# A change to a kernel

A Trainium2 kernel in raw Bass for eight cores. Each change is traced through the code before it is run; then its result is given, and at the end why.

## The reference

~~~python
import math
import jax, jax.numpy as jnp
from jax import lax
import numpy as np
D_MODEL = 1024
BATCH = 4
SEQ = 4096
DEPTH = 1
D_MIX = D_MODEL
W_A = D_MIX // 2
W_B = D_MIX - W_A
CHUNK = 128
HEADS_A = 8
DH_A = W_A // HEADS_A
SPATIAL_INIT_STD = 0.02
S5_GROUP = 16
S5_GROUPS = W_B // S5_GROUP
S5_STATE = 64
DT_MIN = 1e-3
DT_MAX = 1e-1
N_EXPERT_GROUPS = 4
EXPERTS_PER_GROUP = 8
TOP_K = 2
D_EXPERT = 256
PLE_DIM = 256
EPS = 1e-6
kernel_name = "hymba_gmlp_s5_hmoe_block"
def rmsnorm(x, g):
    xf = x.astype(jnp.float32)
    y = xf * lax.rsqrt(jnp.mean(xf * xf, axis=-1, keepdims=True) + EPS)
    return (y * g.astype(jnp.float32)).astype(x.dtype)
def gmlp_mixer(u, v, sgu_gain, w_s, b_s):
    bsz, seq, _ = u.shape
    u = jax.nn.gelu(u)
    v = rmsnorm(jax.nn.gelu(v), sgu_gain)
    v = v.reshape(bsz, seq // CHUNK, CHUNK, HEADS_A, DH_A)
    mask = jnp.tril(jnp.ones((CHUNK, CHUNK), dtype=v.dtype))
    z = jnp.einsum('hts,bcshd->bcthd', w_s * mask, v) + b_s.T[None, None, :, :, None]
    return u * z.reshape(bsz, seq, W_A)
def s5_mixer(s, a_re, a_im, log_dt, b_re, b_im, c_re, c_im, d_skip, w_glu, b_glu):
    dtype = s.dtype
    f32 = jnp.float32
    bsz, seq, _ = s.shape
    sf = s.astype(f32)
    lam = lax.complex(a_re.astype(f32), a_im.astype(f32))
    dt = jnp.exp(log_dt.astype(f32))[:, None]
    a_bar = jnp.exp(lam * dt)
    b_mat = lax.complex(b_re.astype(f32), b_im.astype(f32))
    b_bar = ((a_bar - 1.0) / lam)[..., None] * b_mat
    ug = sf.reshape(bsz, seq, S5_GROUPS, S5_GROUP).astype(jnp.complex64)
    bu = jnp.einsum('gpc,bsgc->bsgp', b_bar, ug)
    a_seq = jnp.broadcast_to(a_bar, bu.shape)
    def combine(left, right):
        a_l, b_l = left
        a_r, b_r = right
        return a_r * a_l, a_r * b_l + b_r
    _, states = lax.associative_scan(combine, (a_seq, bu), axis=1)
    c_mat = lax.complex(c_re.astype(f32), c_im.astype(f32))
    y = jnp.einsum('gcp,bsgp->bsgc', c_mat, states).real.reshape(bsz, seq, W_B)
    y = jax.nn.gelu(y + d_skip.astype(f32) * sf)
    gl = y @ w_glu.astype(f32) + b_glu.astype(f32)
    out = gl[..., :W_B] * jax.nn.sigmoid(gl[..., W_B:])
    return out.astype(dtype)
def hier_moe(xn, w_coarse, b_coarse, w_fine, b_fine, w_gate_e, w_up_e, w_down_e):
    bsz, seq, d = xn.shape
    n = bsz * seq
    xt = xn.reshape(n, d)
    xf = xt.astype(jnp.float32)
    pc = jax.nn.softmax(xf @ w_coarse.astype(jnp.float32) + b_coarse.astype(jnp.float32), axis=-1)
    g_sel = jnp.argmax(pc, axis=-1)
    p_g = jnp.max(pc, axis=-1)
    lf_all = jnp.einsum('nd,gde->nge', xf, w_fine.astype(jnp.float32)) + b_fine.astype(jnp.float32)
    lf = jnp.take_along_axis(lf_all, g_sel[:, None, None], axis=1)[:, 0]
    pf = jax.nn.softmax(lf, axis=-1)
    top_v, top_i = lax.top_k(pf, TOP_K)
    top_w = top_v / jnp.sum(top_v, axis=-1, keepdims=True) * p_g[:, None]
    comb_e = jnp.sum(jax.nn.one_hot(top_i, EXPERTS_PER_GROUP, dtype=jnp.float32) * top_w[..., None], axis=1)
    comb = (jax.nn.one_hot(g_sel, N_EXPERT_GROUPS, dtype=jnp.float32)[:, :, None] * comb_e[:, None, :]).astype(xt.dtype)
    y = jnp.zeros((n, d), dtype=xt.dtype)
    for g in range(N_EXPERT_GROUPS):
        h = jax.nn.silu(jnp.einsum('nd,edf->nef', xt, w_gate_e[g])) * jnp.einsum('nd,edf->nef', xt, w_up_e[g])
        y = y + jnp.einsum('nef,efd->nd', h * comb[:, g, :, None], w_down_e[g])
    return y.reshape(bsz, seq, d)
def setup_inputs(seed: int = 0) -> dict:
    key = jax.random.key(seed)
    ks = iter(jax.random.split(key, 40))
    L, D = DEPTH, D_MODEL
    G, P, C = S5_GROUPS, S5_STATE, S5_GROUP
    NG, EPG, F = N_EXPERT_GROUPS, EXPERTS_PER_GROUP, D_EXPERT
    nrm = lambda shape, std: jax.random.normal(next(ks), shape, jnp.float32) * std
    gain = lambda shape: 1.0 + nrm(shape, 0.02)
    n_idx = jnp.arange(P, dtype=jnp.float32)
    return {
        "x": nrm((BATCH, SEQ, D), 1.0),
        "p": nrm((L, BATCH, SEQ, PLE_DIM), 1.0),
        "norm1": gain((L, D)),
        "w_in": nrm((L, D, 2 * W_A + W_B), D ** -0.5),
        "sgu_norm": gain((L, W_A)),
        "w_spatial": nrm((L, HEADS_A, CHUNK, CHUNK), SPATIAL_INIT_STD),
        "b_spatial": gain((L, HEADS_A, CHUNK)),
        "a_re": -0.5 + nrm((L, G, P), 0.01),
        "a_im": math.pi * n_idx[None, None, :] + nrm((L, G, P), 0.01),
        "log_dt": jax.random.uniform(next(ks), (L, G), jnp.float32, math.log(DT_MIN), math.log(DT_MAX)),
        "b_re": nrm((L, G, P, C), (2 * C) ** -0.5),
        "b_im": nrm((L, G, P, C), (2 * C) ** -0.5),
        "c_re": nrm((L, G, C, P), (2 * P) ** -0.5),
        "c_im": nrm((L, G, C, P), (2 * P) ** -0.5),
        "d_skip": nrm((L, W_B), 1.0),
        "w_glu": nrm((L, W_B, 2 * W_B), W_B ** -0.5),
        "b_glu": nrm((L, 2 * W_B), 0.02),
        "out_norm_a": gain((L, W_A)),
        "out_norm_b": gain((L, W_B)),
        "w_out": nrm((L, D_MIX, D), D_MIX ** -0.5),
        "norm2": gain((L, D)),
        "w_coarse": nrm((L, D, NG), D ** -0.5),
        "b_coarse": nrm((L, NG), 0.01),
        "w_fine": nrm((L, NG, D, EPG), D ** -0.5),
        "b_fine": nrm((L, NG, EPG), 0.01),
        "w_gate_e": nrm((L, NG, EPG, D, F), D ** -0.5),
        "w_up_e": nrm((L, NG, EPG, D, F), D ** -0.5),
        "w_down_e": nrm((L, NG, EPG, F, D), F ** -0.5),
        "norm3": gain((L, D)),
        "w_ple_gate": nrm((L, D, D), D ** -0.5),
        "w_ple_proj": nrm((L, PLE_DIM, D), PLE_DIM ** -0.5),
        "final_norm": gain((D,)),
    }
def reference(x, p, norm1, w_in, sgu_norm, w_spatial, b_spatial, a_re, a_im, log_dt,
              b_re, b_im, c_re, c_im, d_skip, w_glu, b_glu, out_norm_a, out_norm_b,
              w_out, norm2, w_coarse, b_coarse, w_fine, b_fine, w_gate_e, w_up_e,
              w_down_e, norm3, w_ple_gate, w_ple_proj, final_norm):
    h = x
    for i in range(DEPTH):
        hn = rmsnorm(h, norm1[i])
        proj = hn @ w_in[i]
        u = proj[..., :W_A]
        v = proj[..., W_A:2 * W_A]
        s = proj[..., 2 * W_A:]
        o_a = gmlp_mixer(u, v, sgu_norm[i], w_spatial[i], b_spatial[i])
        o_b = s5_mixer(s, a_re[i], a_im[i], log_dt[i], b_re[i], b_im[i], c_re[i], c_im[i],
                       d_skip[i], w_glu[i], b_glu[i])
        mix = jnp.concatenate([rmsnorm(o_a, out_norm_a[i]), rmsnorm(o_b, out_norm_b[i])], axis=-1)
        h = h + mix @ w_out[i]
        h = h + hier_moe(rmsnorm(h, norm2[i]), w_coarse[i], b_coarse[i], w_fine[i], b_fine[i],
                         w_gate_e[i], w_up_e[i], w_down_e[i])
        gate = jax.nn.sigmoid(rmsnorm(h, norm3[i]) @ w_ple_gate[i])
        h = h + gate * (p[i] @ w_ple_proj[i])
    return rmsnorm(h, final_norm)
~~~

## The kernel

This version passes the check below. Parts that the changes do not touch are left out, as marked.

~~~python
import math
import numpy as np
import ml_dtypes
from contextlib import ExitStack
import concourse.bass as bass
import concourse.mybir as mybir
from concourse.bass_utils import run_bass_kernel_spmd
F32 = mybir.dt.float32
BF16 = mybir.dt.bfloat16
I32 = mybir.dt.int32
AF = mybir.ActivationFunctionType
ALU = mybir.AluOpType
SAME_ENG_WAIT = True
N_DMA_SEMS = 132
DMA_CLS = {"hw": (0, 12), "sw": (12, 8), "w0": (20, 8), "wl": (28, 8), "gat": (36, 8), "sct": (44, 8), "out": (52, 8), "xgat": (60, 2), "xsct": (62, 2), "xwl": (64, 2)}
for _e in range(32):
    DMA_CLS[f"xg{_e}"] = (68 + 2 * _e, 1)
    DMA_CLS[f"xs{_e}"] = (69 + 2 * _e, 1)
NO_HALO = False
NE = 32
NB = 10
NBB = 7
NCOL = 152
NTAIL = 24
BASE = 16512
TOP = 229344
WSZ = 128 * 6144
EPS = 1e-6
NTOK = 2048
GELU = AF.Gelu_apprx_tanh
def _is_psum_key(k):
    if isinstance(k, tuple):
        k = k[0]
    return isinstance(k, str) and k.startswith("ps")
class Op:
    __slots__ = ("eng", "fn", "deps", "signal", "seq", "is_dma", "slot", "target", "idx", "blk", "seg", "cls", "cost", "grp", "size")
KEYT = {}
class V:
    def __init__(self, ap, keys, t=None):
        self.ap = ap
        self.keys = tuple(keys) if isinstance(keys, (list, tuple)) else (keys,)
        self.t = t
    def __getitem__(self, idx):
        return V(self.ap[idx], self.keys, self.t)
    def rk(self, *keys):
        if self.t is not None:
            for k in keys:
                assert KEYT.setdefault(k, self.t) == self.t, k
        return V(self.ap, keys, self.t)
    def re(self, pattern, **kw):
        return V(self.ap.rearrange(pattern, **kw), self.keys, self.t)
    def bc(self, shape):
        return V(self.ap.broadcast_to(list(shape)), self.keys, self.t)
    def us(self, d):
        return V(self.ap.unsqueeze(d), self.keys, self.t)
def _n(x):
    n = 1
    for d in x.ap.shape[1:]:
        n *= d
    return n
class Mem:
    def __init__(self, lo, hi):
        self.cur = lo
        self.hi = hi
    def take(self, shape, dtype):
        n = 4 if dtype in (F32, I32) else 2
        for d in shape[1:]:
            n *= d
        off = self.cur
        self.cur = off + (n + 31) // 32 * 32
        assert self.cur <= self.hi, (shape, self.cur, self.hi)
        return off
class Prog:
# ... lines 74 to 76 left out
        self.es = ExitStack()
# ... lines 78 to 92 left out
    def claim(self, key, lo, hi):
        t = len(self.tiles)
        inherit = set()
        for old in self.tiles:
            if old["lo"] < hi and lo < old["hi"]:
                inherit |= old["ops"]
                old["live"] = False
        self.tiles.append({"lo": lo, "hi": hi, "ops": set(), "inherit": inherit, "live": True, "key": key})
        assert key not in KEYT, key
        KEYT[key] = t
        return t
    def tile(self, shape, dtype, key=None, es=None, track=True):
        self.uid += 1
        name = f"t{self.uid}"
        off = (es or self.mem).take(shape, dtype)
        n = 4 if dtype in (F32, I32) else 2
        for d in shape[1:]:
            n *= d
        t = self.nc.alloc_sbuf_tensor_at(name, list(shape), dtype, offset=off)
        key = key or name
        return V(t[:], key, self.claim(key, off, off + n) if track else None)
    def ptile(self, shape, dtype, key=None, es=None):
        self.uid += 1
        name = f"p{self.uid}"
        n = 4 if dtype in (F32, I32) else 2
        for d in shape[1:]:
            n *= d
        es = es or self.es
        t = es.enter_context(self.nc.psum_tensor(name, list(shape), dtype))
        at = self.pbank
        self.pbank += (n + 2047) // 2048
        def back():
            self.pbank = at
        es.callback(back)
        key = key or name
        lo = (1 << 24) + at * 2048
        return V(t[:], key, self.claim(key, lo, lo + (n + 2047) // 2048 * 2048))
    def _s(self, k):
        s = self.st.get(k)
        if s is None:
            s = self.st[k] = {"w": [], "r": [], "war": [], "pw": [], "pr": [], "blk": None}
            if k in KEYT:
                s["war"] = list(self.tiles[KEYT[k]]["inherit"])
        if self.blk != s["blk"]:
            if self.blk is not None:
                s["pw"] = list(set(s["pw"] + s["w"]))
                s["pr"] = list(set(s["pr"] + s["r"] + s["war"]))
            s["blk"] = self.blk
        return s
# ... lines 142 to 207 left out
    def barrier(self):
        deps = set(self.last.values()) | set(self.dmas_since_barrier)
        self.dmas_since_barrier = []
        for e in ("pe", "act", "dve", "pool", "sp"):
            self.add(e, None, extra_deps=deps)
        self.st = {k: v for k, v in self.st.items() if k in self.keep}
        for tl in self.tiles:
            tl["ops"] = set()
            tl["inherit"] = set()
        self.seg += 1
# ... lines 218 to 294 left out
    def emit(self, final_wait_keys=()):
# ... lines 296 to 298 left out
        def skip_same(dop, op):
            return dop.eng == op.eng and (not op.is_dma) and (dop.eng == "pe" or not SAME_ENG_WAIT)
# ... lines 301 to 340 left out
        sems = {e: self.es.enter_context(nc.semaphore(f"sem_{e}")) for e in engs}
        dsem = [self.es.enter_context(nc.semaphore(f"dsem{i}")) for i in range(N_DMA_SEMS)]
# ... lines 343 to 380 left out
            def note(op):
                nonlocal done_seq
                if op.is_dma:
                    done_dma[op.slot] = op.target
                elif op.signal:
                    done_seq = op.seq
# ... lines 387 to 421 left out
            def _(e):
                run("pe", e)
            @block.scalar
            def _(e):
                run("act", e)
            @block.vector
            def _(e):
                run("dve", e)
            @block.gpsimd
            def _(e):
                for most in (NTOK - 1, 2 * NTOK - 1):
                    self.bounds[most] = e.alloc_register(f"bound{most}")
                    e.reg_mov(self.bounds[most], most)
                run("pool", e)
            @block.sync
            def _(e):
                run("sp", e)
        self.es.close()
    def _rw(self, out, ins, pw):
        reads = []
        for x in ins:
            if isinstance(x, V):
                reads.extend(x.keys)
        if pw:
            return dict(reads=reads, pwrites=list(out.keys))
        return dict(reads=reads, writes=list(out.keys))
    @staticmethod
    def _c(eng, n, k):
        if eng == "dve":
            return int(65 + max(110, k * n))
        if eng == "act":
            return int(210 + 0.83 * n)
        return int(300 + 2.2 * n) if n > 1 else 450
    @staticmethod
    def _a(x):
        return x.ap if isinstance(x, V) else x
    def tt(self, out, a, b, op, eng="dve", pw=False):
        self.add(eng, lambda e: e.tensor_tensor(out=out.ap, in0=a.ap, in1=b.ap, op=op), cost=self._c(eng, _n(out), 1.14), **self._rw(out, (a, b), pw))
    def ts(self, out, a, s1, op0, s2=None, op1=None, eng="dve", pw=False):
        kw = {}
        if op1 is not None:
            kw["op1"] = op1
        self.add(eng, lambda e: e.tensor_scalar(out=out.ap, in0=a.ap, scalar1=self._a(s1), scalar2=self._a(s2), op0=op0, **kw),
                 cost=self._c(eng, _n(out), 0.6) if eng == "dve" else 300, **self._rw(out, (a, s1, s2), pw))
    def stt(self, out, a, s, b, op0, op1, pw=False):
        self.add("dve", lambda e: e.scalar_tensor_tensor(out=out.ap, in0=a.ap, scalar=self._a(s), in1=b.ap, op0=op0, op1=op1),
                 cost=self._c("dve", _n(out), 1.2), **self._rw(out, (a, s, b), pw))
    def actf(self, out, a, func, scale=None, bias=None, accum=None, pw=False):
        kw = {}
        if scale is not None:
            kw["scale"] = self._a(scale)
        if bias is not None:
            kw["bias"] = self._a(bias)
        rw = self._rw(out, (a, scale, bias), pw)
        if accum is not None:
            kw["accum_out"] = accum.ap
            rw.setdefault("writes", [])
            rw["writes"] = list(rw["writes"]) + list(accum.keys)
        self.add("act", lambda e: e.activation(out=out.ap, in_=a.ap, func=func, **kw), cost=self._c("act", _n(out), 1) + (190 if accum is not None else 0), **rw)
    def cp(self, out, a, eng="dve", pw=False):
        if eng == "act":
            self.add("act", lambda e: e.copy(out=out.ap, in_=a.ap), cost=self._c("act", _n(out), 1), **self._rw(out, (a,), pw))
        else:
            self.add(eng, lambda e: e.tensor_copy(out=out.ap, in_=a.ap), cost=self._c(eng, _n(out), 0.8), **self._rw(out, (a,), pw))
    def mm(self, out, lhsT, rhs, start, stop):
        if start:
            self.grp += 1
            self.mmg = self.grp
        self.add("pe", lambda e: e.matmul(out.ap, lhsT=lhsT.ap, rhs=rhs.ap, start=start, stop=stop),
                 reads=list(lhsT.keys) + list(rhs.keys), pwrites=list(out.keys), grp=self.mmg, cost=(120 + _n(rhs)) if lhsT.ap.dtype == F32 else 30 + int(0.42 * _n(rhs)))
    def tr(self, out, a, ident):
        self.add("pe", lambda e: e.transpose(out=out.ap, in_=a.ap, identity=ident.ap),
                 reads=list(a.keys) + list(ident.keys), pwrites=list(out.keys), cost=260 if a.ap.dtype == F32 else 100)
    def scan(self, out, d0, d1, init):
        self.add("dve", lambda e: e.tensor_tensor_scan(out=out.ap, data0=d0.ap, data1=d1.ap, initial=self._a(init),
                                                        op0=ALU.mult, op1=ALU.add),
                 cost=int(65 + 4.1 * _n(out)), **self._rw(out, (d0, d1, init), True))
    def recip(self, out, a):
        self.add("dve", lambda e: e.reciprocal(out=out.ap, in_=a.ap), **self._rw(out, (a,), False))
    def dma(self, out, a, q="sp", pw=False, cls=None, **kw):
        oap = self._a(out)
        iap = self._a(a)
        rd = list(a.keys) if isinstance(a, V) else []
        wk = list(out.keys) if isinstance(out, V) else ["OUT"]
        which = dict(pwrites=wk) if (pw or not isinstance(out, V)) else dict(writes=wk)
        size = 4
        for d in oap.shape:
            size *= d
        self.add(q, lambda e: e.dma_start(out=oap, in_=iap, **kw), reads=rd, is_dma=True, cls=cls, size=size, cost=(1000 if q == "pool" else 400), **which)
    def gather(self, out, table, idx, most, cls="gat"):
        self.add("pool", lambda e: e.indirect_dma_start(out=out.ap, out_offset=None, in_=table.ap,
                                                        in_offset=bass.IndirectOffsetOnAxis(ap=idx.ap, axis=0),
                                                        bounds_check=self.bounds[most], oob_is_err=False),
                 reads=list(table.keys) + list(idx.keys), writes=list(out.keys), is_dma=True, cls=cls)
    def scatter(self, table, idx, a, most, cls="sct"):
        self.add("pool", lambda e: e.indirect_dma_start(out=table.ap, out_offset=bass.IndirectOffsetOnAxis(ap=idx.ap, axis=0),
                                                        in_=a.ap, in_offset=None, bounds_check=self.bounds[most], oob_is_err=False),
                 reads=list(a.keys) + list(idx.keys), pwrites=list(table.keys), is_dma=True, cls=cls)
def pipeline(nt, stages, t0=0):
    ns = len(stages)
    for step in range(nt - t0 + ns - 1):
        for s_ in reversed(range(ns)):
            t = t0 + step - s_
            if t0 <= t < nt:
                stages[s_](t)
def build_program(nc):
    KEYT.clear()
    P = Prog(nc)
    P.sched = {0, 2}
    I = {}
    def din(name, shape, dt=F32):
        I[name] = nc.dram_tensor(name, list(shape), dt, kind="ExternalInput").ap()
# ... lines 534 to 544 left out
    out_d = nc.dram_tensor("out", [NTOK, 1024], F32, kind="ExternalOutput").ap()
    xnd = V(nc.dram_tensor("xnd", [NTOK, 1024], BF16, kind="Internal").ap(), "xnd")
    hd = nc.dram_tensor("hd", [NTOK, 1024], F32, kind="Internal").ap()
    yd = V(nc.dram_tensor("yd", [2 * NTOK, 1024], F32, kind="Internal").ap(), "yd")
    P.mem = Mem(BASE, TOP)
    ident = P.tile([128, 128], F32, "ident")
    identb = P.tile([128, 128], BF16, "identb")
    P.dma(ident, I["ident"])
    P.cp(identb, ident)
    GOFF = P.mem.cur
    gbc = [None]
    P.mem.cur = GOFF + 4096
    HLO = P.mem.cur + 32
    es_t = Mem(HLO, TOP)
    wts = P.tile([128, 2, 16], F32, "wts", es=es_t)
    gidx = P.tile([128, NCOL], I32, "gidx", es=es_t)
    sidx = P.tile([128, NCOL], I32, "sidx", es=es_t)
    fl = P.tile([1, 32], I32, "fl", es=es_t)
    tfl = P.tile([1, 1], I32, "tfl", es=es_t)
    tend = P.tile([128, 32], F32, "tend", es=es_t)
    pcol = P.tile([128, 1], F32, "pcol", es=es_t)
    tsrc = P.tile([1, 32], I32, "tsrc", es=es_t)
    for e_ in range(NE):
# ... lines 568 to 570 left out
    wrf = P.tile([128, 8, 36], F32, "wrf", es=es_t)
    HEND = es_t.cur
    def load_gain(row):
        gbc[0] = P.tile([128, 1024], F32, f"gbc_{row}", es=Mem(GOFF, TOP))
        P.dma(gbc[0], I["gvec"][row:row + 1, :].partition_broadcast(128).rearrange("p a n -> p (a n)"))
    nhalf = P.tile([128, 1], F32, "nhalf")
    P.add("dve", lambda e: e.memset(nhalf.ap, -0.5), writes=["nhalf"])
    def rstd_from_ss(ss, n, tmp, out):
        P.ts(tmp, ss, 1.0 / n, ALU.mult, s2=EPS, op1=ALU.add, eng="pool")
        P.tt(out, tmp, nhalf, ALU.pow, eng="pool")
    sq = P.tile([128, 1024], BF16, "sq", es=Mem(GOFF, GOFF + 4096))
    cst = P.tile([128, 384], F32, "cst", es=Mem(GOFF + 2048, GOFF + 4096))
    P.dma(cst, I["cst"])
    def rows(a, j):
        return a.rearrange("(c j) d -> j c d", j=16)[j]
    at = HEND
    def area(n):
        nonlocal at
        m = (at, at + n)
        at += n
        return m
    A_WG = area(8192); A_RT = area(24576); A_UH = area(16384); A_WV = area(16384); A_WK = area(23040)
    A_ST = area(22528); A_X = area(8192); A_UM = area(16384)
    A_ZB = area(16384); A_PT = area(16384); A_MT = area(16384); A_QT = area(16384); A_TP = (at, TOP)
    sm_ = Mem(*A_TP)
    logit = P.tile([128, 16, 36], F32, "logit", es=sm_)
    ssA = P.tile([128, 48], F32, "ssA", es=sm_); rsA = P.tile([128, 48], F32, "rsA", es=sm_)
    ssB = P.tile([128, 64], F32, "ssB", es=sm_); rsB = P.tile([128, 64], F32, "rsB", es=sm_)
    gT1 = P.tile([128, 8], F32, "gT1", es=sm_); gT2 = P.tile([128, 8], F32, "gT2", es=sm_); goT = P.tile([128, 8], F32, "goT", es=sm_)
    br_bc = P.tile([128, 36], F32, "br_bc", es=sm_)
    xin_r = P.tile([128, 16], F32, "xin_r", es=sm_); xin_i = P.tile([128, 16], F32, "xin_i", es=sm_)
    cr1 = P.tile([128, 4], F32, "cr1", es=sm_); cr2 = P.tile([128, 4], F32, "cr2", es=sm_)
    P.dma(gT1, I["gT"])
    st_ = Mem(*A_ST)
    xf = [P.tile([128, 1024], F32, f"xf{i}", es=st_) for i in range(3)]
    hx = [P.tile([128, 1024], BF16, f"hx{i}", es=st_) for i in range(3)]
    xTh = [P.tile([128, 8, 128], BF16, f"xTh{i}", es=st_) for i in range(2)]
    nxf = [0]
    def next_xf():
        nxf[0] += 1
        return xf[(nxf[0] - 1) % 3]
    def col(tile_, k):
        return tile_[:, k:k + 1].rk((tile_.keys[0], k))
    def mean_sq(src, n, ss_, rs_):
        P.actf(sq[:, 0:n], src, AF.Square, scale=n ** -0.5, accum=ss_)
        P.ts(ss_, ss_, EPS, ALU.add, eng="pool")
        P.tt(rs_, ss_, nhalf, ALU.pow, eng="pool")
    Wg = P.tile([128, 8, 512], BF16, "Wg", es=Mem(*A_WG))
# ... lines 619 to 625 left out
    Rr = P.tile([128, 16, 128], F32, "Rr", es=rt_); Ri = P.tile([128, 16, 128], F32, "Ri", es=rt_)
    T1 = P.tile([128, 4, 128], F32, "T1", es=rt_); T2 = P.tile([128, 4, 128], F32, "T2", es=rt_)
    TA = P.tile([128, 4, 128], F32, "TA", es=rt_); TB = P.tile([128, 4, 128], F32, "TB", es=rt_)
    QT = P.tile([128, 16, 2, 256], BF16, "QT", es=Mem(*A_QT))
    MT = P.tile([128, 32, 2, 128], BF16, "MT", es=Mem(*A_MT))
    PT = P.tile([128, 16, 2, 2, 128], BF16, "PT", es=Mem(*A_PT))
    Zb = Mem(*A_ZB)
    Zb2 = [P.tile([128, 32, 8, 16], BF16, f"Zb{i}", es=Zb) for i in range(2)]
    uh_ = Mem(*A_UH)
    Ub = [P.tile([128, 32, 128], BF16, f"Ub{i}", es=uh_) for i in range(2)]
    es_ps = ExitStack()
# ... lines 637 to 641 left out
    L = [bank(psL2, k) for k in range(2)]
    Z = [bank(psZ2, k) for k in range(2)]
    G = [bank(psG2, k) for k in range(2)]
    N = [bank(psN2, k) for k in range(2)]
    cnt = {"N": 0, "G": 0, "Z": 0, "x": 0}
    def nxt(name, lst):
        cnt[name] += 1
        return lst[(cnt[name] - 1) % len(lst)]
    sa_ = Mem(A_WV[0], A_WK[1]); sb_ = Mem(A_X[0], A_UM[1])
    smb = lambda shape, key=None, dt=F32: P.tile(shape, dt, key, es=sb_)
    S4 = (128, 8, 8, 16)
    PN = [P.tile(list(S4), F32, es=sa_) for _ in range(2)]
    PX = [P.tile(list(S4), F32, es=sa_) for _ in range(2)]
    QN = [P.tile(list(S4), F32, es=sa_) for _ in range(2)]
    QM = [P.tile(list(S4), F32, es=sa_) for _ in range(2)]
    ctd = [P.tile([128, 1024], F32, es=sb_) for _ in range(2)]
    ctp = P.tile([128, 1024], F32, es=sb_)
    dgt = [P.tile([128, 4, 128], F32, es=sa_) for _ in range(2)]
# ... lines 660 to 666 left out
    def view(t, shape):
        n = 1
        for d in shape[1:]:
            n *= d
        v = t[:, 0:n]
        if len(shape) == 3:
            return v.re("p (a b) -> p a b", a=shape[1])
        if len(shape) == 4:
            return v.re("p (a b c) -> p a b c", a=shape[1], b=shape[2])
        return v
    def newt(shape=(128, 16)):
        return smb(list(shape))
    def cmul(orr, oi, ar, ai, br_, bi_, shape, neg=False, split=False):
        eng = "pool" if split else "dve"
        t2 = view(ctd[0], shape); t4 = view(ctp if split else ctd[1], shape)
        P.tt(orr, ar, br_, ALU.mult, pw=True); P.tt(t2, ai, bi_, ALU.mult)
        P.tt(orr, orr, t2, ALU.subtract, pw=True)
        P.tt(oi, ar, bi_, ALU.mult, eng=eng, pw=True); P.tt(t4, ai, br_, ALU.mult, eng=eng)
        if neg:
            P.stt(oi, oi, -1.0, t4, ALU.mult, ALU.subtract, pw=True)
        else:
            P.tt(oi, oi, t4, ALU.add, eng=eng, pw=True)
    MAGIC = 12582912.0
# ... lines 690 to 713 left out
    def horner(coefs, u):
        acc = newt(); P.ts(acc, u, coefs[-1], ALU.mult)
        for c in reversed(coefs[1:-1]):
            P.stt(acc, acc, c, u, ALU.add, ALU.mult)
        return acc
# ... lines 719 to 758 left out
    rho = P.tile([128, 16], F32, "rho", es=sm_)
# ... lines 760 to 766 left out
    def par(part):
        return slice(part * 8, part * 8 + 8)
    for part in range(2):
# ... lines 770 to 811 left out
        QX = PX
# ... lines 813 to 815 left out
    def front_parts(src_of, q):
        xs_ = next_xf()
        P.dma(xs_, src_of)
        P.dma(hx[q % 3], src_of, q="pool")
        mean_sq(xs_, 1024, col(ssA, q), col(rsA, q))
    def front_t(q):
        n_ = nxt("N", N)
        for dc in range(8):
            P.tr(n_[:, dc * 128:(dc + 1) * 128], hx[q % 3][:, dc * 128:(dc + 1) * 128], identb)
        P.cp(xTh[q % 2].re("p a b -> p (a b)"), n_, eng=("dve" if q % 2 else "act"))
    def s_load(q):
        front_parts(rows(I["xprev"] if q < 16 else I["x"], q % 16), q)
    def s_p(q):
        z_ = nxt("Z", Z)
        for dc in range(8):
            P.mm(z_, xTh[q % 2][:, dc, :], Wg[:, dc, :], dc == 0, dc == 7)
        dst = Zb2[(q // 8) % 2][:, :, q % 8, :]
        zv = z_.re("p (g c) -> p g c", g=32)
        if q % 2:
            P.actf(dst, zv, AF.Copy, scale=col(rsA, q), pw=True)
        else:
            P.ts(dst, zv, col(rsA, q), ALU.mult, pw=True)
    def s_u(q):
        if q % 8 != 7:
            return
        hq = q // 8
        zb = Zb2[hq % 2]
        for g8 in range(4):
            n_ = nxt("N", N)
            for gl in range(8):
                P.tr(n_[:, gl * 128:(gl + 1) * 128], zb[:, g8 * 8 + gl].re("p i c -> p (i c)"), identb)
            P.cp(Ub[hq][:, g8 * 8:(g8 + 1) * 8, :].re("p a b -> p (a b)"), n_, eng=("dve" if g8 % 2 else "act"), pw=True)
    def level1(blk):
        main = blk == 1
# ... lines 850 to 882 left out
    Ub += [P.tile([128, 32, 128], BF16, f"Ub{2 + i}", es=um_) for i in range(2)]
    x_ = Mem(*A_X)
    Xr = P.tile([128, 16, 128], BF16, "Xr", es=x_); Xi = P.tile([128, 16, 128], BF16, "Xi", es=x_)
# ... lines 886 to 891 left out
    Wuv = P.tile([128, 8, 1024], BF16, "Wuv", es=Mem(*A_WV))
    for dc in range(8):
        w_ = next_xf()
        P.dma(w_, I["w_in"][dc * 128:(dc + 1) * 128, 0:1024])
        P.actf(Wuv[:, dc, :], w_, AF.Copy, scale=gT1[:, dc:dc + 1], pw=True)
    wk_ = Mem(*A_WK)
    wsTb = P.tile([128, 8, 128], BF16, "wsTb", es=wk_)
    maskS = P.tile([128, 128], F32, "maskS", es=wk_); P.dma(maskS, I["maskS"])
    bsp = P.tile([128, 512], F32, "bsp", es=wk_); P.dma(bsp, I["bsp"])
    sgu_bc = P.tile([128, 512], F32, "sgu_bc", es=wk_)
# ... lines 902 to 905 left out
    def ring(n, shape, dt, name, es):
        return [P.tile(shape, dt, f"{name}{i}", es=es) for i in range(n)]
    ug = ring(2, [128, 512], F32, "ug", wk_); vg = ring(2, [128, 512], F32, "vg", wk_); oa = ring(2, [128, 512], F32, "oa", wk_)
    vbf = ring(2, [128, 512], BF16, "vbf", wk_); oan = ring(2, [128, 512], BF16, "oan", wk_)
    mixTa = P.tile([128, 4, NTOK], BF16, "mixTa", es=Mem(*A_ZB))
    def g_load(t):
        front_parts(I["x"][t * 128:(t + 1) * 128, :], 32 + t)
    def g_t(t):
        front_t(32 + t)
    def g_uv(t):
        for which, dst in ((1, vg), (0, ug)):
            g_ = nxt("G", G)
            for dc in range(8):
                P.mm(g_, xTh[t % 2][:, dc, :], Wuv[:, dc, which * 512:(which + 1) * 512], dc == 0, dc == 7)
            P.actf(dst[t % 2], g_, GELU, scale=col(rsA, 32 + t))
        mean_sq(vg[t % 2], 512, col(ssB, t), col(rsB, t))
        P.stt(vbf[t % 2], vg[t % 2], col(rsB, t), sgu_bc, ALU.mult, ALU.mult)
    def g_mix(t):
        g_ = nxt("G", G)
        for hh in range(8):
            P.mm(g_[:, hh * 64:(hh + 1) * 64], wsTb[:, hh, :], vbf[t % 2][:, hh * 64:(hh + 1) * 64], True, True)
        P.tt(oa[t % 2], g_, bsp, ALU.add)
        P.tt(oa[t % 2], oa[t % 2], ug[t % 2], ALU.mult)
        mean_sq(oa[t % 2], 512, col(ssB, 16 + t), col(rsB, 16 + t))
        P.actf(oan[t % 2], oa[t % 2], AF.Copy, scale=col(rsB, 16 + t))
    def g_tr(t):
        n_ = nxt("N", N)
        for ct in range(4):
            P.tr(n_[:, ct * 128:(ct + 1) * 128], oan[t % 2][:, ct * 128:(ct + 1) * 128], identb)
        P.cp(mixTa[:, :, t * 128:(t + 1) * 128], n_[:, 0:512].re("p (a b) -> p a b", a=4), eng="dve", pw=True)
    gst = [g_load, nop1, g_t, g_uv, g_mix, g_tr]
    pipeline(16, gst)
# ... lines 938 to 940 left out
    yT = P.tile([128, 4, 16, 128], BF16, "yT", es=Mem(*A_UH))
    mixTb = P.tile([128, 16, 4, 128], BF16, "mixTb", es=Mem(*A_PT))
    Wglu = P.tile([128, 4, 1024], BF16, "Wglu", es=Mem(*A_WG))
    P.dma(Wglu, I["w_glu"].rearrange("(c p) f -> p c f", p=128), q="pool")
    b2 = Mem(o_.cur, A_RT[1])
    bg2 = P.tile([2, 1024], BF16, "bg2", es=b2); on2 = P.tile([2, 128], BF16, "on2", es=b2)
# ... lines 947 to 955 left out
    def yunit(u):
        ct, uu = u // 2, u % 2
        pb = L if u % 2 == 0 else Z
        for h in range(2):
            hp = slice(64 * h, 64 * h + 64)
            for q in range(2):
# ... lines 962 to 967 left out
                P.mm(o[:, 128:256], Ub[3][:, g, :], MT[:, g, 0, :], False, True)
            dst = ybf[ct % 2].re("p j (q h c) -> p h q j c", q=4, h=2)[:, h, 2 * uu:2 * uu + 2]
            P.actf(dst, pb[h].re("p (q j c) -> p q j c", q=2, j=16), GELU, pw=True)
    def ytr(ct):
        for j8 in range(2):
            n_ = nxt("N", N)
            for j in range(8):
                P.tr(n_[:, j * 128:(j + 1) * 128], ybf[ct % 2][:, j8 * 8 + j, :], identb)
            P.cp(yT[:, ct, j8 * 8:(j8 + 1) * 8].re("p j c -> p (j c)"), n_, eng=("dve" if j8 else "act"), pw=True)
    for ct in range(4):
        yunit(2 * ct)
# ... lines 979 to 982 left out
    def l_mm(j):
        pb = L if j % 2 == 0 else Z
        for hh in range(2):
            P.mm(pb[hh], on2, bg2[:, hh * 512:(hh + 1) * 512], True, False)
            for ct in range(4):
                P.mm(pb[hh], yT[:, ct, j, :], Wglu[:, ct, hh * 512:(hh + 1) * 512], False, ct == 3)
        P.actf(gs_[j % 2], pb[1], AF.Sigmoid)
        P.tt(ga[j % 2], pb[0], gs_[j % 2], ALU.mult)
        mean_sq(ga[j % 2], 512, col(ssB, 32 + j), col(rsB, 32 + j))
    def l_o(j):
        P.ts(obn[j % 4], ga[j % 2], col(rsB, 32 + j), ALU.mult)
    def l_t(j):
        if j % 2 == 0:
            return
        n_ = nxt("N", N)
        for jj in range(2):
            for ct in range(4):
                P.tr(n_[:, (jj * 4 + ct) * 128:(jj * 4 + ct + 1) * 128], obn[(j - 1 + jj) % 4][:, ct * 128:(ct + 1) * 128], identb)
        P.cp(mixTb[:, j - 1:j + 1].re("p j k c -> p (j k c)"), n_, eng="act", pw=True)
    pipeline(16, [l_mm, l_o, l_t])
    Wout = P.tile([128, 8, 1024], BF16, "Wout", es=Mem(*A_MT))
    P.dma(goT, I["goT"])
    for kk in range(8):
        w_ = next_xf()
        P.dma(w_, I["w_out"][kk * 128:(kk + 1) * 128, :])
        P.actf(Wout[:, kk, :], w_, AF.Copy, scale=goT[:, kk:kk + 1], pw=True)
    P.dma(gT2, I["gT2"])
    P.dma(br_bc, I["br"].partition_broadcast(128).rearrange("p a n -> p (a n)"))
    P.dma(wrf, I["wr"].rearrange("(c p) f -> p c f", p=128))
    P.tt(wrf, wrf, gT2.us(2).bc((128, 8, 36)), ALU.mult)
    RLO = HEND + NB * 12288
# ... lines 1014 to 1016 left out
    gain2 = P.tile([128, 1024], F32, "gain2", es=h2_)
# ... lines 1018 to 1020 left out
    def hdr(t):
        return V(rows(hd, t), ("hd", t))
    def t_load(t):
        xres[t] = next_xf()
        P.dma(xres[t], rows(I["x"], t))
    def t_mm(t):
        for hh in range(2):
            for kk in range(8):
                lhs = mTa[:, kk, t, :] if kk < 4 else mixTb[:, t, kk - 4, :]
                P.mm(Z[hh], lhs, Wout[:, kk, hh * 512:(hh + 1) * 512], kk == 0, kk == 7)
        P.tt(hst[t % 3], xres[t], psZ2.re("p a b -> p (a b)").rk(("psZx", 0), ("psZx", 1)), ALU.add)
        P.dma(hdr(t), hst[t % 3])
        mean_sq(hst[t % 3], 1024, col(ssB, 48 + t), col(rsB, 48 + t))
    def t_h(t):
        P.stt(xhi[t % 2], hst[t % 3], col(rsB, 48 + t), gain2, ALU.mult, ALU.mult)
        P.dma(V(rows(xnd.ap, t), "xnd"), xhi[t % 2], pw=True)
        for hh in range(2):
            for k_ in range(4):
                P.tr(L[hh][:, k_ * 128:(k_ + 1) * 128], hst[t % 3][:, (hh * 4 + k_) * 128:(hh * 4 + k_ + 1) * 128], ident)
            P.cp(hT[t % 2][:, hh * 4:(hh + 1) * 4, :].re("p a b -> p (a b)"), L[hh], eng="act", pw=True)
    def t_r(t):
        g_ = nxt("G", G)
        for dc in range(8):
            P.mm(g_[:, 0:36], hT[t % 2][:, dc, :], wrf[:, dc, :], dc == 0, dc == 7)
        P.stt(logit[:, t, :], g_[:, 0:36], col(rsB, 48 + t), br_bc, ALU.mult, ALU.add, pw=True)
    tst = [t_load, nop1, t_mm, t_h, t_r]
    pipeline(16, tst)
    es_ps.close()
    wring = P.tile([128, NB * 6144], BF16, "wring", es=Mem(HEND, TOP), track=False)
    P.keep = {("W", k) for k in range(NB)}
    for e_ in range(NB):
# ... lines 1052 to 1057 left out
    rt = lambda shape, dt=F32: P.tile(shape, dt, None, es=es_r)
    AXX = mybir.AxisListType.X
    def reduce_x(out, in_, op):
        P.add("dve", lambda e: e.tensor_reduce(out=out.ap, in_=in_.ap, axis=AXX, op=op),
              reads=list(in_.keys), writes=list(out.keys))
# ... lines 1063 to 1070 left out
    S4 = (128, 16, 4); S8 = (128, 16, 8)
    def onehot_max(src, desc, shape, mx):
        reduce_x(mx, src, ALU.max)
        ge = rt(list(shape)); P.tt(ge, src, mx.us(2).bc(shape), ALU.is_ge)
        P.tt(ge, ge, desc.us(1).bc(shape), ALU.mult)
        mk = rt([128, 16]); reduce_x(mk, ge, ALU.max)
        oh = rt(list(shape)); P.tt(oh, desc.us(1).bc(shape), mk.us(2).bc(shape), ALU.is_equal)
        return oh
# ... lines 1079 to 1081 left out
    ec = rt([128, 16, 4]); P.tt(ec, lc, mxc.us(2).bc(S4), ALU.subtract)
    P.actf(ec, ec, AF.Exp)
    sec = rt([128, 16]); reduce_x(sec, ec, ALU.add)
    pg = rt([128, 16]); P.recip(pg, sec)
    SGE = (128, 16, 4, 8)
    msk = rt(list(SGE)); P.tt(msk, logit[:, :, 4:36].re("p t (g e) -> p t g e", g=4), ohg.us(3).bc(SGE), ALU.mult)
# ... lines 1088 to 1092 left out
    q = rt([128, 16]); P.tt(q, m2, m1, ALU.subtract)
    P.actf(q, q, AF.Exp)
    M1 = rt(list(SGE)); P.tt(M1, ohg.us(3).bc(SGE), oh1.us(2).bc(SGE), ALU.mult)
    M2 = rt(list(SGE)); P.tt(M2, ohg.us(3).bc(SGE), oh2.us(2).bc(SGE), ALU.mult)
# ... lines 1097 to 1102 left out
    P.recip(w1d, w1d)
    P.tt(wts[:, 0, :], w1d, pg, ALU.mult, pw=True)
    P.tt(wts[:, 1, :], wts[:, 0, :], q, ALU.mult, pw=True)
    es_ps = ExitStack()
    psRank = P.ptile([128, 512], F32, "psRank", es=es_ps)
    psNe = P.ptile([128, 512], F32, "psNe", es=es_ps)
    psIdx = P.ptile([128, 512], F32, "psIdx", es=es_ps)
    P.mm(psNe[:, 0:32], onesb, cum[:, 15, :], True, True)
    P.mm(psRank, lneg, Mb.re("p t e -> p (t e)"), True, False)
    P.mm(psRank, onesb, cum.re("p t e -> p (t e)"), False, True)
    MAGIC2 = 12582912.0
    HB = 63.5 / 128
# ... lines 1115 to 1129 left out
    slot = rt([128, 2, 16])
    for k, Mk in enumerate((M1, M2)):
        Mf = Mk.re("p t g e -> p t (g e)")
        P.tt(Mf, Mf, slots, ALU.mult)
# ... lines 1134 to 1139 left out
    RH = [rt([128, 8, NCOL]) for _ in range(4)]
# ... lines 1141 to 1149 left out
            P.mm(psIdx[:, 0:NCOL], ol[:, jj, :], rh[:, jj, :], j == 0, j == 31)
    emp = rt([128, NCOL]); P.ts(emp, psIdx[:, 0:NCOL], 0.0, ALU.is_equal, s2=16384.0, op1=ALU.mult)
    row = rt([128, NCOL]); P.stt(row, psIdx[:, 0:NCOL], -1.0, emp, ALU.add, ALU.add)
    P.cp(sidx, row, eng="act")
    P.ts(emp, row, float(NTOK) - 0.5, ALU.is_gt, s2=-float(NTOK), op1=ALU.mult)
    P.tt(gidx, row, emp, ALU.add)
    P.barrier()
    es_ps.close()
    def ringm(n, shape, dt, name):
        return [P.tile(shape, dt, f"{name}{i}", es=es_m) for i in range(n)]
    gT3 = P.tile([128, 8], F32, "gT3", es=es_m); P.dma(gT3, I["gT3"])
    gbc2 = P.tile([128, 1024], F32, "gbc2", es=Mem(GOFF, GOFF + 4096))
    P.dma(gbc2, I["gvec"][3:4, :].partition_broadcast(128).rearrange("p a n -> p (a n)"))
    NXG = 4
    stg = ringm(3, [128, 2048], F32, "stg")
    xg = ringm(NXG, [128, 2, 1024], BF16, "xg")
    xgT = ringm(2, [128, 8, 256], BF16, "xgT")
    gsb = ringm(2, [128, 512], BF16, "gsb")
    heT = ringm(2, [128, 2, 256], BF16, "heT")
    ysb = ringm(4, [128, 1024], F32, "ysb")
    xgX = ringm(1, [128, 2, 1024], BF16, "xgX")[0]
    xgTX = ringm(1, [128, 8, 256], BF16, "xgTX")[0]
    heTX = ringm(1, [128, 2, 256], BF16, "heTX")[0]
    es_ps = ExitStack()
    psXg = [P.ptile([128, 8, 128], BF16, f"psXg{i}", es=es_ps) for i in range(2)]
    psG = P.ptile([128, 2, 256], F32, "psG", es=es_ps)
    psU = P.ptile([128, 2, 256], F32, "psU", es=es_ps)
    psY = [P.ptile([128, 512], F32, f"psY{i}", es=es_ps) for i in range(4)]
    for t_ in xg + [xgX]:
        P.add("pool", lambda e, t_=t_: e.memset(t_.ap, 0.0), writes=[(t_.keys[0], 0), (t_.keys[0], 1)])
    yn = [0]
    def half(t_, c):
        return t_[:, c, :].rk((t_.keys[0], c))
    def c_t(src, dst, nc_):
        for c in range(nc_):
            for dc in range(8):
                P.tr(psXg[c][:, dc, :], half(src, c)[:, dc * 128:(dc + 1) * 128], identb)
            P.cp(dst[:, :, c * 128:(c + 1) * 128], psXg[c], pw=True)
    def c_u(k, xT_, n=256):
        for a, ps in ((0, psG), (1, psU)):
            for ft in range(2):
                for dc in range(8):
                    c0 = k * 6144 + a * 2048 + dc * 256 + ft * 128
                    P.mm(ps[:, ft, 0:n], ring[:, c0:c0 + 128].rk(("W", k)), xT_[:, dc, 0:n], dc == 0, dc == 7)
    def c_g(dst, b, n=256):
        g_ = gsb[b].re("p (a n) -> p a n", a=2)[:, :, 0:n]
        P.actf(g_, psG[:, :, 0:n], AF.Silu)
        P.tt(dst[:, :, 0:n], g_, psU[:, :, 0:n], ALU.mult)
    def c_d(k, hT_, c, col, scls):
        w = ring[:, k * 6144 + 4096:(k + 1) * 6144].rk(("W", k))
        y_ = ysb[yn[0] % 4]
        yn[0] += 1
        for hh in range(2):
            for ft in range(2):
                c0 = ft * 1024 + hh * 512
                P.mm(psY[2 * c + hh], hT_[:, ft, c * 128:(c + 1) * 128], w[:, c0:c0 + 512], ft == 0, ft == 1)
            P.cp(y_[:, hh * 512:(hh + 1) * 512], psY[2 * c + hh], eng=("dve" if hh == 0 else "act"), pw=True)
        P.scatter(yd, sidx[:, col:col + 1], y_, 2 * NTOK - 1, cls=scls)
    def xgather(cols, blk, cls):
        P.blk = blk
        for c, col in enumerate(cols):
            P.gather(half(xgX, c), xnd, gidx[:, col:col + 1], NTOK - 1, cls=cls)
        P.blk = None
    def extra(cols, blk, k, scls):
        P.blk = blk
        n_ = len(cols)
        c_t(xgX, xgTX, n_)
        c_u(k, xgTX, 128 * n_)
        c_g(heTX, 0, 128 * n_)
        for c in range(n_):
            c_d(k, heTX, c, cols[c], scls)
        P.blk = None
    Wpg = ring[:, 12288:20480].re("p (c f) -> p c f", c=8).rk("Wpg")
    Wpp = ring[:, 20480:22528].re("p (c f) -> p c f", c=2).rk("Wpp")
    pieces = [(e_, j) for e_ in range(NB, NE) for j in range(3)]
    points = {}
    for n in range(len(pieces)):
        f_ = pieces[n][0]
        q_ = 1 + n * 80 // len(pieces)
        assert 3 * (f_ - NB) + 1 <= q_ <= 3 * (f_ - 2) + 1
        points.setdefault(q_, []).append(n)
    NW = len(pieces)
    for j in range(4):
        pieces.append((NE, j))
        points.setdefault(82 + 3 * j, []).append(NW + j)
    pieces.append((NE + 1, 0))
    points.setdefault(94, []).append(NW + 4)
    nst = [0]
    def stage_piece():
        n = nst[0]
        if n >= len(pieces):
            return
        nst[0] += 1
        e_, j = pieces[n]
        if e_ < NE:
            src = I["wall"][e_ * WSZ:(e_ + 1) * WSZ].rearrange("(p n) -> p n", p=128)[:, j * 2048:(j + 1) * 2048]
            P.dma(stg[n % 3], src, cls="wl")
            return
        w = I["w_pg"][j * 256:(j + 1) * 256, :] if e_ == NE else I["w_pp"]
        P.dma(stg[n % 3].re("p (c f) -> p c f", c=2), w.rearrange("(c p) f -> p c f", p=128), cls="wl")
    def cast_point(q_):
        for n in points.get(q_, []):
            e_, j = pieces[n]
            st = stg[n % 3]
            if e_ >= NE:
                for q in range(2):
                    if e_ == NE:
                        dst = Wpg[:, 2 * j + q, :].rk("Wpg", ("W", 2), ("W", 3))
                        sc_ = gT3[:, 2 * j + q:2 * j + q + 1]
                    else:
                        dst = Wpp[:, q, :].rk("Wpp", ("W", 3))
                        sc_ = None
                    src = st[:, q * 1024:(q + 1) * 1024]
                    if sc_ is None:
                        P.cp(dst, src, eng=("dve" if q == 0 else "act"), pw=True)
                    elif q == 0:
                        P.ts(dst, src, sc_, ALU.mult, pw=True)
                    else:
                        P.actf(dst, src, AF.Copy, scale=sc_, pw=True)
                stage_piece()
                continue
            c0 = (e_ % NB) * 6144 + j * 2048
            for q in range(2):
                P.cp(ring[:, c0 + q * 1024:c0 + (q + 1) * 1024].rk(("W", e_ % NB)), st[:, q * 1024:(q + 1) * 1024], eng=("dve" if q == 0 else "act"), pw=True)
            stage_piece()
    for _ in range(3):
        stage_piece()
    NH = 9
    hrow = []
    pst = []
    def c_early():
        es_h = Mem(HEND + 4 * 12288, HEND + 8 * 12288)
        hrow.extend(P.tile([128, 1024], F32, f"hrow{i}", es=es_h) for i in range(NH))
        pst.extend(P.tile([128, 256], F32, f"ptst{i}", es=es_h) for i in range(3))
        for t in range(NH):
            P.dma(hrow[t], hdr(t))
        for t in range(3):
            P.dma(pst[t], rows(I["p"], t))
    def m_w(e_):
        for c in range(2):
            P.gather(half(xg[e_ % NXG], c), xnd, gidx[:, 2 * e_ + c:2 * e_ + c + 1], NTOK - 1)
    def m_t(e_):
        c_t(xg[e_ % NXG], xgT[e_ % 2], 2)
    def m_u(e_):
        c_u(e_ % NB, xgT[e_ % 2])
    def m_g(e_):
        c_g(heT[e_ % 2], e_ % 2)
    def m_x(e_):
        xgather([64 + 2 * e_, 65 + 2 * e_], ("xa", e_), f"xg{e_}")
    def m_d(e_):
        for c in range(2):
            c_d(e_ % NB, heT[e_ % 2], c, 2 * e_ + c, "sct")
        extra([64 + 2 * e_, 65 + 2 * e_], ("x", e_), e_ % NB, f"xs{e_}")
        if e_ + 1 < NE:
            m_x(e_ + 1)
        if e_ == 28:
            c_early()
    nop = lambda i: None
    assert NE % NB == 2
    m_x(0)
    for st_ in range(NE + 6):
        for lag, fn_ in ((0, m_w), (5, m_g), (6, lambda e_: cast_point(3 * e_)), (6, m_d), (6, lambda e_: cast_point(3 * e_ + 1)), (3, m_t), (4, m_u), (6, lambda e_: cast_point(3 * e_ + 2))):
            if 0 <= st_ - lag < NE:
                fn_(st_ - lag)
    P.blk = "tail"
    tcol = P.tile([128, 1], F32, "tcol", es=es_m)
    tcolb = P.tile([128, 1], BF16, "tcolb", es=es_m)
    tcm = P.tile([128, 32], F32, "tcm", es=es_m)
    P.ts(tcm, tend, pcol, ALU.is_le)
    P.add("dve", lambda e: e.tensor_reduce(out=tcol.ap, in_=tcm.ap, axis=mybir.AxisListType.X, op=ALU.add),
          reads=list(tcm.keys), writes=list(tcol.keys))
    P.ts(tcolb, tcol, float(NE - 1), ALU.min)
    P.mm(psY[0][0:1, 0:32], tcolb, identb[:, 0:32], True, True)
    P.ts(tsrc, psY[0][0:1, 0:32], float(WSZ), ALU.mult)
    def tload(i):
        k = i % 2
        def fn(e):
            with e.register(f"tl{i}") as r:
                e.reg_load(r, tsrc.ap[0:1, i:i + 1])
                v = bass.RuntimeValue.of_register_unchecked(r, min_val=0, max_val=(NE - 1) * WSZ)
                ins = e.dma_start(out=ring.ap[:, k * 6144:(k + 1) * 6144], in_=I["wall"][bass.ds(v, WSZ)].rearrange("(p n) -> p n", p=128),
                                  max_dma_last_dim=8192)
                got = e.get_value_cache().lookup(v * 4)
                if got is not None:
                    e.free_register(got.val)
            return ins
# ... lines 1336 to 1340 left out
        P.blk = "tail"
    P.blk = None
    P.keep = {f"hrow{i}" for i in range(9)} | {f"ptst{i}" for i in range(3)}
    P.barrier()
    P.keep = set()
    es_ps.close()
    es_3 = Mem(HEND + 8 * 12288, TOP - 4096)
    def ring3(n, shape, dt, name):
        return [P.tile(shape, dt, f"{name}{i}", es=es_3) for i in range(n)]
# ... lines 1350 to 1353 left out
    sq3 = P.tile([128, 1024], BF16, "sq3", es=es_3)
# ... lines 1355 to 1357 left out
    sr3 = [ring3(NS3, [128, 1], F32, f"sr3{j}_") for j in range(2)]
    es_ps = ExitStack()
    psT3 = [P.ptile([128, 8, 128], BF16, f"psT3{i}", es=es_ps) for i in range(2)]
    psP3 = P.ptile([128, 8, 128], BF16, "psP3", es=es_ps)
    psGt = [P.ptile([128, 512], F32, f"psGt{i}", es=es_ps) for i in range(3)]
    psPp = [P.ptile([128, 512], F32, f"psPp{i}", es=es_ps) for i in range(2)]
    def hk_(t):
        return hrow[t % NH]
    ygs = [ring3(2, [128, 1024], F32, f"yg{k}_") for k in range(2)]
    def c_sg(t):
        if t >= 3:
            P.dma(pst[t % 3], rows(I["p"], t))
        if t >= NH:
            P.dma(hk_(t), hdr(t))
        for k in range(2):
            P.dma(ygs[k][t % 2], V(rows(yd.ap[k * NTOK:(k + 1) * NTOK, :], t), "yd"))
    def c_s0(t):
        for k in range(2):
            P.stt(hk_(t), ygs[k][t % 2], wts[:, k, t:t + 1], hk_(t), ALU.mult, ALU.add)
        P.actf(sq3, hk_(t), AF.Square, accum=ss3[0][t % NS3])
        rstd_from_ss(ss3[0][t % NS3], 1024, st3[0][t % NS3], sr3[0][t % NS3])
    def c_s1(t):
        P.cp(xh3[t % 2], hk_(t), eng="act")
        P.cp(pbf[t % 2], pst[t % 3], eng="act")
        for dc in range(8):
            P.tr(psT3[t % 2][:, dc, :], xh3[t % 2][:, dc * 128:(dc + 1) * 128], identb)
        for kk in range(2):
            P.tr(pslot(t)[:, kk, :], pbf[t % 2][:, kk * 128:(kk + 1) * 128], identb)
    def pslot(t):
        b = 2 * (t % 2)
        return psP3[:, b:b + 2, :]
    def c_s1b(t):
        P.cp(x3T[t % 2], psT3[t % 2], eng="act")
        P.cp(pTt[t % 2], pslot(t), eng="act")
    def c_s2(t):
        for hh in range(2):
            hs = slice(hh * 512, (hh + 1) * 512)
            g_ = psGt[(2 * t + hh) % 3]
            for dc in range(8):
                P.mm(g_, x3T[t % 2][:, dc, :], Wpg[:, dc, hs], dc == 0, dc == 7)
            for kk in range(2):
                P.mm(psPp[hh], pTt[t % 2][:, kk, :], Wpp[:, kk, hs], kk == 0, kk == 1)
            P.actf(gts[t % 2][:, hs].rk(("gts", t % 2, hh)), g_, AF.Sigmoid, scale=sr3[0][t % NS3])
            P.tt(gts[t % 2][:, hs].rk(("gts", t % 2, hh)), gts[t % 2][:, hs].rk(("gts", t % 2, hh)), psPp[hh], ALU.mult)
    def c_s3(t):
        P.tt(hk_(t), hk_(t), gts[t % 2].rk(("gts", t % 2, 0), ("gts", t % 2, 1)), ALU.add, eng="pool")
    def c_s4(t):
        P.actf(sq3, hk_(t), AF.Square, accum=ss3[1][t % NS3])
        rstd_from_ss(ss3[1][t % NS3], 1024, st3[1][t % NS3], sr3[1][t % NS3])
    def c_s5(t):
        P.stt(ost[t % 2], hk_(t), sr3[1][t % NS3], gbc2, ALU.mult, ALU.mult)
        P.dma(rows(out_d, t), ost[t % 2])
    pipeline(16, [c_sg, c_s0, c_s1, c_s1b, c_s2, c_s3, c_s4, c_s5])
    P.barrier()
    es_ps.close()
    P.emit(final_wait_keys=["OUT"])
    return nc
# ... lines 1415 to 1429 left out
def _pg(a):
    return np.ascontiguousarray(a.reshape(16, 2, 64).transpose(1, 2, 0).reshape(128, 16))
def _pgc(a):
    return np.ascontiguousarray(a.reshape(16, 2, 64, 16).transpose(1, 2, 0, 3).reshape(128, 256))
def make_in_maps(inputs):
# ... lines 1435 to 1454 left out
    shared["dcol"] = np.ascontiguousarray(np.tile(f("d_skip")[0].reshape(32, 16).T, (8, 1)))
# ... lines 1456 to 1472 left out
def run(inputs, cores=8):
    nc = bass.Bass("TRN2", target_bir_lowering=False)
    build_program(nc)
    in_maps = make_in_maps(inputs)[:cores]
    res = run_bass_kernel_spmd(nc, in_maps, core_ids=list(range(cores)))
    return res.results
def kernel(**inputs):
    results = run(inputs)
    out = np.zeros((4, 4096, 1024), np.float32)
    for c in range(8):
        b, half = c // 2, c % 2
        out[b, half * NTOK:(half + 1) * NTOK] = results[c]["out"]
    return out
~~~

## The check

Each version is built for the chip and then run in the instruction-level simulator with its race detector on. The run must end, and the outputs must be finite and agree with the reference within bounds. A version can fail by a data race, a semaphore race, a deadlock, NaN or inf, wrong values, a read of memory that it has not written, or a refusal by the build. The simulator fills memory that was never written with NaN and refuses most reads of bytes that still belong to an earlier tile.

## Change 1, to the kernel above

~~~diff
--- before.py
+++ after.py
@@ -1171,34 +1171,44 @@
     xgTX = ringm(1, [128, 8, 256], BF16, "xgTX")[0]
     heTX = ringm(1, [128, 2, 256], BF16, "heTX")[0]
     es_ps = ExitStack()
-    psXg = [P.ptile([128, 8, 128], BF16, f"psXg{i}", es=es_ps) for i in range(2)]
+    psXg_ = [P.ptile([128, 8, 128], BF16, f"psXg{i}", es=es_ps) for i in range(2)]
     psG = P.ptile([128, 2, 256], F32, "psG", es=es_ps)
     psU = P.ptile([128, 2, 256], F32, "psU", es=es_ps)
     psY = [P.ptile([128, 512], F32, f"psY{i}", es=es_ps) for i in range(4)]
+    gsbX = ringm(1, [128, 512], BF16, "gsbX")[0]
+    ysbX = V(xgX.re("p a b -> p (a b)").ap.bitcast(F32), ((xgX.keys[0], 0), (xgX.keys[0], 1)))
+    psXX = [V(psY[c].ap.bitcast(BF16), psY[c].keys).re("p (a b) -> p a b", a=8) for c in range(2)]
+    psGX = psY[2].re("p (a b) -> p a b", a=2)
+    psUX = psY[3].re("p (a b) -> p a b", a=2)
     for t_ in xg + [xgX]:
         P.add("pool", lambda e, t_=t_: e.memset(t_.ap, 0.0), writes=[(t_.keys[0], 0), (t_.keys[0], 1)])
     yn = [0]
     def half(t_, c):
         return t_[:, c, :].rk((t_.keys[0], c))
-    def c_t(src, dst, nc_):
+    def c_t(src, dst, nc_, ps=None):
+        psXg = ps or psXg_
         for c in range(nc_):
             for dc in range(8):
                 P.tr(psXg[c][:, dc, :], half(src, c)[:, dc * 128:(dc + 1) * 128], identb)
             P.cp(dst[:, :, c * 128:(c + 1) * 128], psXg[c], pw=True)
-    def c_u(k, xT_, n=256):
-        for a, ps in ((0, psG), (1, psU)):
+    def c_u(k, xT_, n=256, pg=None):
+        for a, ps in enumerate(pg or (psG, psU)):
             for ft in range(2):
                 for dc in range(8):
                     c0 = k * 6144 + a * 2048 + dc * 256 + ft * 128
                     P.mm(ps[:, ft, 0:n], ring[:, c0:c0 + 128].rk(("W", k)), xT_[:, dc, 0:n], dc == 0, dc == 7)
-    def c_g(dst, b, n=256):
-        g_ = gsb[b].re("p (a n) -> p a n", a=2)[:, :, 0:n]
-        P.actf(g_, psG[:, :, 0:n], AF.Silu)
-        P.tt(dst[:, :, 0:n], g_, psU[:, :, 0:n], ALU.mult)
-    def c_d(k, hT_, c, col, scls):
+    def c_g(dst, gb, n=256, pg=None):
+        pG, pU = pg or (psG, psU)
+        g_ = gb.re("p (a n) -> p a n", a=2)[:, :, 0:n]
+        P.actf(g_, pG[:, :, 0:n], AF.Silu)
+        P.tt(dst[:, :, 0:n], g_, pU[:, :, 0:n], ALU.mult)
+    def c_d(k, hT_, c, col, scls, yx=None):
         w = ring[:, k * 6144 + 4096:(k + 1) * 6144].rk(("W", k))
-        y_ = ysb[yn[0] % 4]
-        yn[0] += 1
+        if yx is not None:
+            y_ = yx
+        else:
+            y_ = ysb[yn[0] % 4]
+            yn[0] += 1
         for hh in range(2):
             for ft in range(2):
                 c0 = ft * 1024 + hh * 512
@@ -1213,11 +1223,11 @@
     def extra(cols, blk, k, scls):
         P.blk = blk
         n_ = len(cols)
-        c_t(xgX, xgTX, n_)
-        c_u(k, xgTX, 128 * n_)
-        c_g(heTX, 0, 128 * n_)
+        c_t(xgX, xgTX, n_, psXX)
+        c_u(k, xgTX, 128 * n_, (psGX, psUX))
+        c_g(heTX, gsbX, 128 * n_, (psGX, psUX))
         for c in range(n_):
-            c_d(k, heTX, c, cols[c], scls)
+            c_d(k, heTX, c, cols[c], scls, ysbX)
         P.blk = None
     Wpg = ring[:, 12288:20480].re("p (c f) -> p c f", c=8).rk("Wpg")
     Wpp = ring[:, 20480:22528].re("p (c f) -> p c f", c=2).rk("Wpp")
@@ -1293,7 +1303,7 @@
     def m_u(e_):
         c_u(e_ % NB, xgT[e_ % 2])
     def m_g(e_):
-        c_g(heT[e_ % 2], e_ % 2)
+        c_g(heT[e_ % 2], gsb[e_ % 2])
     def m_x(e_):
         xgather([64 + 2 * e_, 65 + 2 * e_], ("xa", e_), f"xg{e_}")
     def m_d(e_):
~~~

### Trace

1. The diff, hunk by hunk.
- Hunk 1: `psXg` becomes `psXg_`. New SBUF tile `gsbX` [128, 512] bf16. `ysbX` is an fp32 view of `xgX` under keys ("xgX0", 0) and ("xgX0", 1). `psXX[c]` is a bf16 view of `psY[c]`, c = 0, 1; `psGX` is `psY[2]`, `psUX` is `psY[3]`. `c_t`, `c_u`, `c_g`, `c_d` gain optional buffer arguments; `c_g` takes a tile, not an index.
- Hunk 2: `extra` passes `psXX`, `(psGX, psUX)`, `gsbX`, `ysbX`.
- Hunk 3: `m_g` passes `gsb[e_ % 2]`.

2. Main path. `ps or psXg_` and `pg or (psG, psU)` fall back to the old tiles; `gsb[e_ % 2]` is what `gsb[b]` selected. `yn` now advances only in `m_d`: expert 0 takes `ysb` slots 0, 1, expert 15 takes 30 % 4 = 2 and 3, expert 31 takes 62 % 4 = 2 and 3. Each slot keeps its own key, so reuse is still declared.

3. Shapes and legality. `xgX` is 2 × 1024 bf16 = 4096 bytes per partition, so `ysbX` is [128, 1024] fp32, the shape of `ysb`; `Mem.take` rounds to 32 bytes, so the start is 4-byte aligned. `psY[c]` is 2048 bytes = 1024 bf16; `a=8` gives [128, 8, 128]. The Trainium skill, "PSUM — Partial Sum Buffer", warns that a 2-byte transpose writes whole 4-byte words; each output here is 128 elements at unit step from byte 256·dc, so each pair is an aligned word. `psGX[:, ft, 0:256]` is 256 fp32 columns inside one bank. The `Silu` reads PSUM on ScalarE; `P.tt` has one PSUM input, `pU`, and one SBUF input. The scatter moves fp32 to fp32 `yd`. No PSUM tile is added: 2 + 1 + 1 + 4 = 8 banks.

4. SBUF space. `gsbX` adds 1024 bytes to `es_m`. The printed tiles sum to 32 + 24576 + 16384 + 8192 + 2048 + 2048 + 16384 + 4096 + 4096 + 1024 + 1024 = 79904, plus 192 for `tcol`, `tcolb`, `tcm`: 80096. If the arena began right after the ring, at `HEND + 122880` with HEND about 24000, roughly 82500 bytes would remain. The definition of `es_m` is left out, so the bound is not settled by printed lines.

5. Can the bank reuse inside `extra` overwrite unread data? `V(..., psY[c].keys)` keeps the keys "psY0" to "psY3". For expert 0, `m_d` runs `c_d` c = 0 (banks psY0, psY1) and c = 1 (psY2, psY3); each `P.cp` reads its bank key. `extra` then transposes into psY0 and psY1 with `pwrites` on those keys, after the recorded readers. `c_u` writes psY2 and psY3, `c_g` reads them, `c_d` c = 0 writes psY0, psY1 (last read by the `P.cp` to `xgTX`), c = 1 writes psY2, psY3 (last read by the `Silu` and `P.tt`). Every write-after-read pair shares a key. The same sequence holds for experts 15 and 31. Readers of one bank in one phase are a single engine: psY0 DVE, psY1 DVE then ACT with a PE write between, psY2 ACT then DVE with a PE write between, psY3 DVE then ACT likewise.

6. Written-bits. In `c_u`, ft = 0 runs dc 0..7 with `start=(dc == 0)`, then ft = 1 starts in the same bank. The page of step 3 states that a first matmul clears bits, not data, so ft = 0's finished sum stays readable. All sixteen carry `pwrites` on one key, with one `grp` per ft; ft = 1's start must not fall inside ft = 0's group, and here PE issues them in traced order. `c_d` opens each bank with `ft == 0`, so the bits left by transposes do not matter.

7. First reads. `gsbX[:, :, 0:n]` is written by the `Silu` and read over the same range. `ysbX` is written in two halves, hh = 0 bytes 0..2047 by DVE and hh = 1 bytes 2048..4095 by ACT, before `P.scatter` reads all 4096. `psXX[c]` gets all eight dc slices before its copy.

8. Does `ysbX` clobber `xgX` before it is read? The transposes read `half(src, c)` under ("xgX0", c). The copies into `ysbX` declare `pwrites` on both keys; they also follow by data: transpose, `xgTX`, `c_u`, `heTX`, `c_d`. Both halves are consumed before any result exists. For c = 1 the copies overwrite what the c = 0 scatter reads; the scatter declares `reads=list(a.keys)`, both keys, so the copies depend on that DMA. The next `xgather` declares `writes` on ("xgX0", c), which follows both scatters. How `add` turns these into waits is left out.

9. Semaphores. `xs{e}` has one slot, 69 + 2e; two scatters used it before as well. Now the second issues only after copies that wait for the first, so targets 16 and 32 are met in sequence. The new cross-block edge is scatter in block ("x", e) to gather in block ("xa", e + 1). `_s` carries it through `s["pr"]` when `self.blk` changes. If those blocks are skipped at run time, `note` and `done_dma` account for the counts; those lines in `emit` are mostly left out. A DMA-to-DMA wait from a scatter to a gather across these blocks is new, and it stays open.

10. Stale contents of `xgX`. Empty slots get `emp` = 16384, so `row` = 16383 and `gidx` = 16383 − 2048 = 14335, above `NTOK - 1`; with `oob_is_err=False` the gather leaves those rows alone. They used to hold zeros or old bf16 tokens. After one executed `extra` they hold fp32 results read as bf16 pairs. The low half of an fp32 word is mantissa bits; as bf16 its exponent field is all ones for about 1 in 256 values, which is inf or NaN. Over 1024 low halves per partition, nearly every stale row holds some.

11. Where does that NaN go? The transpose turns a row into a token column of `xgTX`. In `c_u` the token is a moving column, so the NaN stays in that column of psGX and psUX; in `c_d` it is a stationary column, so it stays in that partition of `psY` and `ysbX`. `sidx` = 16383 exceeds `2 * NTOK - 1`, and the scatter drops the row. This relies on the transpose moving values; were it evaluated as a product with `identb`, NaN × 0 would spread over all tokens. The output is clean under the first reading, but NaN still passes through PE, the `Silu` and DVE on the way.

12. Does this path run twice? Main columns hold 256 slots per expert; 4096 assignments over 32 experts average 128. `fl` [1, 32] int32, `P.blk` and per-expert semaphore slots point to blocks guarded by a flag, but the guard lines are left out. An expert above 256 is twice the mean; two such experts on one core are needed for step 10 to bite. If the blocks ran unguarded, expert 1 would already transpose the all-zero results of expert 0's empty rows, which stay zero: silu(0) × 0 = 0 gives `ysbX` = 0. NaN bits therefore need a first `extra` with real tokens, then a later one with empty rows.

13. Weighing. No fault is certain. Possible ones, in order: NaN on the way (step 10), needing real overflow tokens followed by another executed block; the cross-block wait of step 9; the 1024 bytes of step 4. The riskiest new access is the copy into `ysbX` over `xgX`, closed by the keys `((xgX.keys[0], 0), (xgX.keys[0], 1))`. The version is expected to pass.

Verdict before the run: it passes the check (chance of passing: 66 in 100).

### Result

The version produced NaN or inf.

~~~text
NonfiniteError: p244 has 45 nan elements, 0.034332275390625%
~~~

## Why change 1 failed

Another version passed the same check. Against the failing version:

~~~diff
--- before.py
+++ after.py
@@ -1176,7 +1176,7 @@
     psU = P.ptile([128, 2, 256], F32, "psU", es=es_ps)
     psY = [P.ptile([128, 512], F32, f"psY{i}", es=es_ps) for i in range(4)]
     gsbX = ringm(1, [128, 512], BF16, "gsbX")[0]
-    ysbX = V(xgX.re("p a b -> p (a b)").ap.bitcast(F32), ((xgX.keys[0], 0), (xgX.keys[0], 1)))
+    ysbX = V(xgTX.re("p a b -> p (a b)").ap.bitcast(F32), xgTX.keys)
     psXX = [V(psY[c].ap.bitcast(BF16), psY[c].keys).re("p (a b) -> p a b", a=8) for c in range(2)]
     psGX = psY[2].re("p (a b) -> p a b", a=2)
     psUX = psY[3].re("p (a b) -> p a b", a=2)
~~~

`ysbX` is an fp32 view of `xgX`, so the copies in `c_d` replace the zeros that the `memset` put there. In the passing kernel `xgX` held only those zeros or bf16 tokens. The next `xgather` skips empty slots (`gidx` 14335 > 2047, `oob_is_err=False`), and `c_t` transposes all 128 rows. A low half of an fp32 word, read as bf16, has an all-ones exponent about once in 256.

45 / 0.00034332 = 131072 = 128 × 1024 bf16, so p244 is likely a `psY` bank under its `psXX` view; the message names no instruction. At 512 low halves per row, 45 NaN fits about 22 stale rows. The deciding rule is the message's: a NaN in an intermediate tensor can stop the run, whatever reaches `out`.

The repair lays `ysbX` over `xgTX`, also 4096 bytes. `c_t` rewrites columns 0..128·n_ there before `c_u` reads `0:n`, so no stale byte is read. This is a cure. `psXX` and `gsbX` stay and pass.

On a chip (not run) the scatter drops those rows (`sidx` 16383 > 4095), provided the transpose only moves values, as a count below 128 suggests for the simulator. The Trainium skill, "TensorE: Matmul & The Clock Gate", writes a transpose as a product with the identity and does not say how it treats NaN.

The trace in hindsight. Step 10 had the mechanism; steps 12 and 13 discounted it. Step 12 argued "An expert above 256 is twice the mean; two such experts on one core are needed". That assumed near-even routing without checking. The printed code reserves 64 overflow columns plus `NTAIL = 24` of `NCOL = 152`, so heavy overflow is planned for. No step visited the "tail" block, whose `tload` and columns likely feed `extra` too.

Step 10 also needs a correction: `ysbX` is written once per c, so only the last column's results remain in `xgX`. The trigger is real tokens in that last column, then a gather with empty slots.

Step 11 noted NaN "on the way", which the check counts as a failure whatever reaches `out`. Step 13 should have forecast NaN or inf. It also called the copy into `ysbX` over `xgX` "closed by the keys", but the keys only order the accesses; they do not put the zeros back into the rows that the next gather skips. The scatter-to-gather wait of step 9 is gone from the passing version; the 1024 bytes of step 4 remain in it.

To carry over. When a change reuses a buffer under another dtype, check whether its original writer fills every row. A bounds-checked gather that skips rows, backed by a one-time memset, leaves the new bytes to be read under the old dtype.
